# A change to a kernel

A Trainium2 kernel in Tile for eight cores. Each change is traced through the code before it is run; then its result is given, and at the end why.

## The inputs

From the reference program:

~~~python
D_MODEL = 1024
BATCH = 1
SEQ = 512
DEPTH = 2
RG_WIDTH = 1024
RG_BLOCKS = 16
RG_BLOCK_DIM = RG_WIDTH // RG_BLOCKS
CONV_WIDTH = 4
RG_C = 8.0
SB_HEADS = 8
SB_HEAD_DIM = 64
SB_WIDTH = SB_HEADS * SB_HEAD_DIM
FOX_HEADS = 8
FOX_HEAD_DIM = 64
FOX_WIDTH = FOX_HEADS * FOX_HEAD_DIM
N_BRANCHES = 3
D_FF = 2816
Q_BLOCK = 128
N_SUBLAYERS = 3
EPS = 1e-6
IN_SIZES = (RG_WIDTH, RG_WIDTH, 3 * SB_WIDTH, 3 * FOX_WIDTH, FOX_HEADS, N_BRANCHES * D_MODEL)
N_IN = sum(IN_SIZES)
kernel_name = "hybrid_rglru_stickbreak_fox_macaron_adaln"
~~~

The reference program's inputs, by name, type and shape, before any split over the cores:

~~~text
x: bfloat16 [1, 512, 1024]
c: bfloat16 [1, 1024]
ffn1_norm: bfloat16 [2, 1024]
ffn1_w1: bfloat16 [2, 1024, 2816]
ffn1_w3: bfloat16 [2, 1024, 2816]
ffn1_w2: bfloat16 [2, 2816, 1024]
mix_norm: bfloat16 [2, 1024]
w_in: bfloat16 [2, 1024, 8200]
conv_w: bfloat16 [2, 4, 1024]
conv_b: bfloat16 [2, 1024]
rg_wa: bfloat16 [2, 16, 64, 64]
rg_ba: bfloat16 [2, 1024]
rg_wx: bfloat16 [2, 16, 64, 64]
rg_bx: bfloat16 [2, 1024]
rg_lam: bfloat16 [2, 1024]
fox_bf: bfloat16 [2, 8]
merge_b: bfloat16 [2, 3072]
w_rg: bfloat16 [2, 1024, 1024]
w_sb: bfloat16 [2, 512, 1024]
w_fox: bfloat16 [2, 512, 1024]
w_o: bfloat16 [2, 1024, 1024]
ffn2_norm: bfloat16 [2, 1024]
ffn2_w1: bfloat16 [2, 1024, 2816]
ffn2_w3: bfloat16 [2, 1024, 2816]
ffn2_w2: bfloat16 [2, 2816, 1024]
ada_w: bfloat16 [2, 1024, 9216]
ada_b: bfloat16 [2, 9216]
final_norm: bfloat16 [1024]
final_ada_w: bfloat16 [1024, 2048]
final_ada_b: bfloat16 [2048]
~~~

## The kernel

This version passes the check below.

~~~python
import heapq
import numpy as np
import ml_dtypes
import concourse.bass as bass
import concourse.tile as tile
from concourse import mybir
BF = mybir.dt.bfloat16
F32 = mybir.dt.float32
FR = mybir.dt.float32r
AF = mybir.ActivationFunctionType
OP = mybir.AluOpType
AX = mybir.AxisListType
ET = mybir.EngineType
CORES = ("core_a", "core_b", "hbm")
GROUPS = [list(range(8))]
P = 128
NCH = 4
EPS = 1e-6
CUTS = [(0, 128), (128, 128), (256, 96)]
PE, ACT, DVE, POOL = "pe", "act", "dve", "pool"
MM = 0.064
URGENCY = [
    [-0.46, -0.22, 0.69, 2.51],
    [-0.51, -0.15, 1.09, 1.69],
    [1.23, 0.24, 2.35, 2.53],
    [2.84, 3.19, 3.67, 4.04],
    [4.09, 4.18, 4.56, -0.03],
    [9.38, 6.22, 2.91, 0.67],
    [5.89, 5.85, 7.38, 8.13],
]
KIND = {'qkpost': -1, 'gated': -1}
def input_shard_spec():
    c = CORES
    return {
        "c": (None, c),
        "ffn1_w1": (None, None, c),
        "ffn1_w3": (None, None, c),
        "ffn1_w2": (None, c, None),
        "conv_w": (None, None, c),
        "conv_b": (None, c),
        "rg_wa": (None, c, None, None),
        "rg_ba": (None, c),
        "rg_wx": (None, c, None, None),
        "rg_bx": (None, c),
        "rg_lam": (None, c),
        "fox_bf": (None, c),
        "w_rg": (None, None, c),
        "w_sb": (None, None, c),
        "w_fox": (None, None, c),
        "w_o": (None, c, None),
        "ffn2_w1": (None, None, c),
        "ffn2_w3": (None, None, c),
        "ffn2_w2": (None, c, None),
        "ada_w": (None, c, None),
        "final_ada_w": (c, None),
    }
class Weave:
    HOP = 0.13
    FILL = 0.2
    def __init__(self, banks):
        self.free = {PE: 0.0, ACT: 0.0, DVE: 0.0, POOL: 0.0}
        self.done = {}
        self.banks = [0.0] * banks
        self.streams = []
        self.end = 0.0
        self.cur = None
    def spawn(self, gen, at=None, pri=None):
        st = {"g": gen, "r": self.end if at is None else at, "q": None, "p": self.cur["p"] if pri is None else pri}
        self.streams.append(st)
        self.advance(st)
    def mark(self, key, lat=0.0):
        self.done[key] = self.end + self.HOP + lat
    def release(self, n=1):
        for _ in range(n):
            heapq.heappush(self.banks, self.end + self.HOP)
    def hold(self, n):
        for _ in range(n):
            heapq.heappop(self.banks)
    def advance(self, st):
        prev, self.cur = self.cur, st
        try:
            self._step(st)
        finally:
            self.cur = prev
    def _step(self, st):
        while True:
            try:
                q = next(st["g"])
            except StopIteration:
                self.streams.remove(st)
                return
            if q[0] == "wait":
                st["r"] = max(st["r"], self.end) + q[1]
                continue
            st["q"] = q
            return
    def run(self):
        while self.streams:
            best = None
            for i, st in enumerate(self.streams):
                q = st["q"]
                if q[0] == "need":
                    if q[1] not in self.done:
                        continue
                    key = (max(st["r"], self.done[q[1]]), -1, (), i)
                else:
                    if q[3] > len(self.banks):
                        continue
                    at = max(st["r"], self.free[q[1]])
                    if q[3]:
                        at = max(at, heapq.nsmallest(q[3], self.banks)[-1])
                    key = (at, q[4] + KIND.get(st["g"].__name__, 0), st["p"], i)
                if best is None or key < best[0]:
                    best = (key, st)
            assert best is not None, [s["q"] for s in self.streams]
            (start, *_), st = best
            q = st["q"]
            if q[0] == "need":
                st["r"] = start
                save, self.end = self.end, start
                self.advance(st)
                self.end = save
                continue
            self.end = start + q[2]
            self.free[q[1]] = self.end
            self.hold(q[3])
            if q[1] == PE:
                self.end += self.FILL
            st["r"] = self.end + self.HOP
            self.advance(st)
def seg(eng, cost, banks=0, prio=0):
    return ("seg", eng, cost, banks, prio)
def need(key):
    return ("need", key)
def delay(us):
    return ("wait", us)
def _consts():
    i = np.arange(P)
    ident = np.eye(P)
    negs = np.where(i[None, :] >= i[:, None], -1e30, 0.0)
    neg = np.where(i[None, :] > i[:, None], -1e30, 0.0)
    ones = np.ones((P, P))
    tri = np.where(i[:, None] <= i[None, :], 1.0, 0.0)
    sel = np.zeros((P, 2))
    sel[1, 0] = -1.0
    return np.concatenate([ident, negs, neg, ones, tri, sel], 1).astype(ml_dtypes.bfloat16)
def kernel(tc, ins, outs):
    nc = tc.nc
    pid = nc.sync.partition_id()
    gid = nc.gpsimd.partition_id()
    consts = nc.inline_tensor(_consts(), name="k_consts")
    from contextlib import ExitStack
    with ExitStack() as st:
        const = st.enter_context(tc.sbuf_pool(name="const", bufs=1))
        wt = st.enter_context(tc.sbuf_pool(name="wt", bufs=1))
        act = st.enter_context(tc.sbuf_pool(name="act", bufs=1))
        ps = st.enter_context(tc.psum_pool(name="ps", bufs=1))
        def bank(name):
            return ps.tile([P, 512], F32, tag="bank", bufs=8, name=name)
        K = const.tile([P, 642], BF, name="K")
        ident = K[:, 0:128]
        negs = K[:, 128:256]
        neg = K[:, 256:384]
        ones = K[:, 384:512]
        tri = K[:, 512:640]
        sel = K[:, 640:641]
        xin = const.tile([64, 1024], BF, name="xin")
        crow = const.tile([1, P], BF, name="crow")
        nc.scalar.dma_start(out=crow[:], in_=ins["c"][:, :])
        nc.scalar.dma_start(out=K[:], in_=consts[:, :])
        VR = 32
        vt = const.tile([VR, P], BF, name="vt")
        rows = {}
        nrow = [0]
        nc.vector.memset(vt[:], 0.0)
        vg = const.tile([48, P], BF, name="vg")
        vf = const.tile([24, P], BF, name="vf")
        vb = [const.tile([72, P], BF, name=f"vb{l}") for l in range(2)]
        latel = []
        def put(key, src, n, eng):
            rows[key] = nrow[0]
            o = nrow[0]
            d = eng.dma_start(out=vt[o:o + n, :], in_=src)
            if not latel:
                tc.add_manual_dep(d.ins, HM[NCH - 1, 0].ins.name,
                                  mybir.DependencyInfo(mybir.DependencyClass.Sync, mybir.DependencyReason.DATA),
                                  reason="late")
            latel.append(d)
            nrow[0] += n
        def rows8(ap):
            return ap.rearrange("(v f) -> v f", f=P)
        fbf = const.tile([1, 2], BF, name="fbf")
        for c in range(NCH):
            nc.gpsimd.dma_start(out=xin[c * 16:(c + 1) * 16, :],
                                in_=ins["x"][0].rearrange("(c r t) f -> (c r) t f", r=8, t=16)[bass.ds(gid + 8 * c, 1)].rearrange("o t f -> (o t) f"))
        def late_vecs():
            yield need(("hm", NCH - 1, 0))
            yield seg(POOL, 4.5)
            put("rg_lam", ins["rg_lam"][:, :], 2, nc.gpsimd)
            put("conv_w", ins["conv_w"].rearrange("l k f -> (l k) f"), 8, nc.gpsimd)
            put("conv_b", ins["conv_b"][:, :], 2, nc.gpsimd)
            put("rg_ba", ins["rg_ba"][:, :], 2, nc.gpsimd)
            put("rg_bx", ins["rg_bx"][:, :], 2, nc.gpsimd)
            nc.gpsimd.dma_start(out=fbf[:], in_=ins["fox_bf"].rearrange("l o -> o l"))
            nc.gpsimd.dma_start(out=vb[1][:], in_=rows8(ins["ada_b"][1]))
            nc.gpsimd.dma_start(out=vf[0:8, :], in_=rows8(ins["final_norm"]))
            nc.gpsimd.dma_start(out=vf[8:24, :], in_=rows8(ins["final_ada_b"]))
            put("merge_b", ins["merge_b"].rearrange("l (v s f) -> (l v) (s f)", v=3, s=8)[:, bass.ds(gid * P, P)], 6, nc.gpsimd)
            wv.mark(("late",), 2.0)
        wblk = const.tile([P, 2, 2, P], BF, name="wblk")
        nc.gpsimd.memset(wblk[:], 0.0)
        W = {}
        paced = []
        wv = Weave(8)
        clock = [1.2]
        window = [3.2]
        def wload(out, in_, kb, rate=0.28):
            d = nc.sync.dma_start(out=out, in_=in_)
            dur = kb / 1000.0 / rate
            tot = dur
            for prev, pd in reversed(paced):
                tot += pd
                if tot > window[0] and len(paced) >= 5:
                    tc.add_manual_dep(d.ins, prev.ins.name,
                                      mybir.DependencyInfo(mybir.DependencyClass.Sync, mybir.DependencyReason.DATA),
                                      reason="pace")
                    break
            paced.append((d, dur))
            clock[0] += dur * max(1.0, 2.6 / window[0])
            return clock[0] + 0.8
        ada = {}
        def load_ada(rnd, src, c0, nv):
            ada[rnd] = []
            for v in range(nv):
                t = wt.tile([P, 1024], BF, tag="ada", bufs=6, name=f"ada_{rnd}_{v}")
                e = wload(t[:], src[:, c0 + v * 1024:c0 + (v + 1) * 1024], 262)
                ada[rnd].append(t)
            wv.done["ada", rnd] = e
        def load_ffn(l, n):
            w13 = wt.tile([P, 8, 704], BF, tag="w13", bufs=2, name=f"w13_{l}_{n}")
            s1 = ins[f"ffn{n}_w1"][l].rearrange("(k p) c -> p k c", p=P)
            s3 = ins[f"ffn{n}_w3"][l].rearrange("(k p) c -> p k c", p=P)
            for kh in range(0, 8, 2):
                wload(w13[:, kh:kh + 2, 0:352], s1[:, kh:kh + 2, :], 180)
                e = wload(w13[:, kh:kh + 2, 352:704], s3[:, kh:kh + 2, :], 180)
            w2 = wt.tile([P, 3, 1024], BF, tag="w2", bufs=2, name=f"w2_{l}_{n}")
            s2 = ins[f"ffn{n}_w2"][l]
            for m in range(2):
                wload(w2[:, m, :], s2[m * P:(m + 1) * P, :], 262)
            wload(w2[0:96, 2, :], s2[256:352, :], 196)
            W["f", l, n] = (w13, w2)
            wv.done["w", "f", l, n] = e
        def load_mix(l):
            wi = wt.tile([P, 8, 1026], BF, tag=f"wi{l}", name=f"wi_{l}")
            src = ins["w_in"][l].rearrange("(k p) c -> p k c", p=P)
            pieces = [
                (386, 0, 128), (514, 1024, 128),
                (0, 3584, 64), (64, 2048, 64), (128, 4096, 64), (192, 2560, 64),
                (256, 4608, 64), (320, 3072, 64), (384, 5120, 1),
                (642, 5128, 128), (770, 6152, 128), (898, 7176, 128),
            ]
            for d, s, w in pieces:
                for kh in range(0, 8, 4 if w == 128 else 8):
                    ke = kh + (4 if w == 128 else 8)
                    e = wload(wi[:, kh:ke, d:d + w], src[:, kh:ke, bass.ds(pid * w + s, w)], 2.05 * w * (ke - kh) / 8, 0.175)
            wv.done["w", "m", l] = e
            wr = wt.tile([P, 8, P], BF, name=f"wr_{l}")
            for kh in range(0, 8, 4):
                wload(wr[:, kh:kh + 4], ins["w_rg"][l].rearrange("(k p) c -> p k c", p=P)[:, kh:kh + 4], 131, 0.175)
            wb = wt.tile([P, 8, P], BF, name=f"wb_{l}")
            wload(wb[0:64], ins["w_fox"][l].rearrange("(k p) c -> p k c", p=64), 131, 0.175)
            wload(wb[64:128], ins["w_sb"][l].rearrange("(k p) c -> p k c", p=64), 131, 0.175)
            wo = wt.tile([P, 1024], BF, name=f"wo_{l}")
            wload(wo[:], ins["w_o"][l], 262)
            W["m", l] = (wi, wr, wb, wo)
        load_ada(0, ins["ada_w"][0], 0, 3)
        load_ffn(0, 1)
        load_ada(1, ins["ada_w"][0], 3072, 3)
        for a, nm in ((0, "rg_wa"), (1, "rg_wx")):
            for b in range(2):
                wload(wblk[64 * b:64 * b + 64, :, a, 64 * b:64 * b + 64],
                      ins[nm][:, b].rearrange("l d e -> d l e"), 16)
        load_mix(0)
        window[0] = 2.4
        load_ada(2, ins["ada_w"][0], 6144, 3)
        load_ffn(0, 2)
        load_ada(3, ins["ada_w"][1], 0, 3)
        load_ffn(1, 1)
        load_ada(4, ins["ada_w"][1], 3072, 3)
        load_mix(1)
        load_ada(5, ins["ada_w"][1], 6144, 3)
        load_ffn(1, 2)
        load_ada(6, ins["final_ada_w"], 0, 2)
        half = const.tile([P, 1], F32, name="half")
        nc.vector.memset(half[:], -0.5)
        lnh = const.tile([P, 1], F32, name="lnh")
        nc.vector.memset(lnh[:], float(np.log(0.5)))
        cps = bank("cps")
        wv.hold(2)
        nc.tensor.matmul(cps[:, 0:1], lhsT=crow[:], rhs=ones[0:1, 0:1], start=True, stop=True)
        cact = const.tile([P, 1], BF, name="cact")
        ct = const.tile([P, 1], F32, name="ct")
        nc.scalar.activation(ct[:], cps[:, 0:1], AF.Tanh, scale=0.5)
        nc.vector.tensor_scalar(out=ct[:], in0=ct[:], scalar1=0.5, scalar2=0.5, op0=OP.mult, op1=OP.add)
        nc.vector.tensor_tensor(out=cact[:], in0=ct[:], in1=cps[:, 0:1], op=OP.mult)
        wv.release()
        xcur = [None] * NCH
        xps = bank("xps")
        def load_x():
            yield seg(PE, 0.3)
            for b in range(8):
                nc.tensor.matmul(xps[:, b * 64:(b + 1) * 64], lhsT=xin[:, b * P:(b + 1) * P], rhs=ident[0:64, 0:64], start=True, stop=True)
            xv = xps[:].rearrange("p (b c t) -> p c b t", b=8, c=4)
            for c in range(NCH):
                yield seg(DVE, 0.2)
                xcur[c] = act.tile([P, 8, 16], F32, tag=f"x{c}", bufs=2, name=f"x{c}")
                nc.vector.tensor_copy(xcur[c][:], xv[:, c])
                wv.mark(("x", c))
            wv.release()
        V = const.tile([P, VR], F32, name="V")
        VB = const.tile([P, 3, 72], F32, name="VB")
        def fetch_vecs():
            yield seg(ACT, 1.6)
            nc.scalar.dma_start(out=vb[0][:], in_=rows8(ins["ada_b"][0]))
            for i, nm in enumerate(("ffn1_norm", "mix_norm", "ffn2_norm")):
                nc.scalar.dma_start(out=vg[i * 16:(i + 1) * 16, :], in_=rows8(ins[nm].rearrange("l f -> (l f)")))
        def load_v(i, src, o=0, n=72):
            yield seg(PE, 0.1, 1)
            vps = bank("vps")
            nc.tensor.matmul(vps[:, 0:n], lhsT=src[:], rhs=ident[0:n, 0:n], start=True, stop=True)
            yield seg(DVE, 0.15)
            nc.vector.tensor_copy(VB[:, i, o:o + n], vps[:, 0:n])
            wv.release()
            wv.mark(("vb", i))
        def vec(key, i=0, n=1):
            o = rows[key] + i
            return V[:, o:o + n]
        onesr = const.tile([16, P], FR, name="onesr")
        nc.vector.tensor_copy(onesr[:], ones[0:16, :])
        hv = const.tile([P, 10], F32, name="hv")
        lv = const.tile([P, 5, 2], F32, name="lv")
        cs = lv[:, 4, :]
        cwd = const.tile([P, 8, P], BF, name="cwd")
        bfb = const.tile([P, 2], F32, name="bfb")
        def derived():
            yield need(("late",))
            yield seg(PE, 0.1, 1)
            vps = bank("vps2")
            nc.tensor.matmul(vps[:, 0:VR], lhsT=vt[:], rhs=ident[0:VR, 0:VR], start=True, stop=True)
            wv.spawn(load_v(1, vb[1]))
            wv.spawn(load_v(2, vf, 48, 24))
            yield seg(DVE, 1.8)
            nc.vector.tensor_copy(V[:], vps[:, 0:VR])
            wv.release()
            nc.vector.tensor_scalar(out=hv[:, 0:2], in0=vec("rg_ba", 0, 2), scalar1=0.5, scalar2=None, op0=OP.mult)
            nc.vector.tensor_scalar(out=hv[:, 2:4], in0=vec("rg_bx", 0, 2), scalar1=0.5, scalar2=None, op0=OP.mult)
            nc.vector.tensor_scalar(out=hv[:, 4:10], in0=vec("merge_b", 0, 6), scalar1=0.5, scalar2=None, op0=OP.mult)
            for j in range(8):
                nc.vector.tensor_scalar(out=cwd[:, j, :], in0=ident, scalar1=vec("conv_w", j), scalar2=None, op0=OP.mult)
            yield seg(ACT, 3.0)
            lam = vec("rg_lam", 0, 2)
            nc.scalar.activation(lv[:, 0, :], lam, AF.Abs)
            nc.scalar.activation(lv[:, 1, :], lv[:, 0, :], AF.Exp, scale=-1.0)
            nc.scalar.activation(lv[:, 2, :], lv[:, 1, :], AF.Ln, bias=1.0)
            yield seg(DVE, 0.4)
            nc.vector.tensor_scalar(out=lv[:, 3, :], in0=lam, scalar1=0.0, scalar2=None, op0=OP.min)
            nc.vector.tensor_tensor(out=lv[:, 3, :], in0=lv[:, 2, :], in1=lv[:, 3, :], op=OP.subtract)
            nc.vector.tensor_scalar(out=cs, in0=lv[:, 3, :], scalar1=-4.0, scalar2=None, op0=OP.mult)
            yield seg(PE, 0.1, 1)
            bps = bank("bps")
            nc.tensor.matmul(bps[:, 0:2], lhsT=ones[0:1, :], rhs=fbf[:], start=True, stop=True)
            yield seg(DVE, 0.1)
            nc.vector.tensor_copy(bfb[:], bps[:, 0:2])
            wv.release()
            wv.mark(("derived",))
        mod = const.tile([P, 7, 24], F32, name="mod")
        gsv = const.tile([P, 7, 8], F32, name="gsv")
        gtv = const.tile([P, 6, 8], F32, name="gtv")
        LANES = 24
        def ada_round(rnd, nv):
            yield need(("ada", rnd))
            yield need(("adago", rnd))
            yield seg(PE, 0.03 * nv * 8, 1)
            aps = bank("aps")
            for v, t in enumerate(ada[rnd]):
                for b in range(8):
                    nc.tensor.matmul(aps[:, v * 8 + b:v * 8 + b + 1], lhsT=t[:, b * P:(b + 1) * P], rhs=cact[:], start=True, stop=True)
            yield seg(DVE, 0.1)
            n = nv * 8
            snd = act.tile([P, 24], F32, tag="asnd", bufs=2, name="asnd")
            rcv = act.tile([P, 8, 24], F32, tag="arcv", bufs=2, name="arcv")
            nc.vector.tensor_copy(snd[:, 0:n], aps[:, 0:n])
            if n < 24:
                nc.vector.memset(snd[:, n:24], 0.0)
            wv.release()
            with tc.collective(replica_groups=GROUPS, shared_outs=[rcv[:]], sems=LANES if rnd == 0 else 1, stream="ada") as cc:
                r = cc.sems[0]
                inc = cc.remote_dma_broadcast_einops(rcv[:], snd[:], remote_sem=r, repeat="R p f -> S p R f")
                cc.wait_inc(r, inc, acquire=[rcv[:]])
            yield delay(2.2 if rnd == 0 else 4.5)
            l, k = divmod(rnd, 3)
            vi = 2 if l == 2 else l
            yield need(("vb", vi))
            yield need(("vb", 2))
            yield seg(DVE, 0.8)
            red = act.tile([P, 24], F32, tag="ared", bufs=2, name="ared")
            nc.vector.tensor_reduce(red[:, 0:n], rcv[:, :, 0:n].rearrange("p r v -> p v r"), axis=AX.X, op=OP.add)
            o = 56 if l == 2 else k * 24
            nc.vector.tensor_tensor(out=mod[:, rnd, 0:n], in0=red[:, 0:n], in1=VB[:, vi, o:o + n], op=OP.add)
            g0 = 48 if l == 2 else k * 16 + l * 8
            nc.vector.scalar_tensor_tensor(out=gsv[:, rnd, :], in0=mod[:, rnd, 8:16], scalar=1.0,
                                           in1=VB[:, 2, g0:g0 + 8], op0=OP.add, op1=OP.mult)
            if rnd < 6:
                gs = 0.5 if k == 1 else 0.25
                nc.vector.tensor_scalar(out=gtv[:, rnd, :], in0=mod[:, rnd, 16:24], scalar1=gs, scalar2=gs,
                                        op0=OP.mult, op1=OP.add)
            wv.mark(("mod", rnd))
        def over_tok(ap):
            return ap.unsqueeze(2).broadcast_to([P, 8, 16])
        def agl():
            return 3.0 if wv.end < 18 else 5.2 if wv.end < 28 else 2.0 if wv.end < 100 else 1.6
        def gather(c, src, tag, buf):
            dst = act.tile([P, 8, P], BF, tag=buf, bufs=2 if buf.startswith("hr") else 1, name=tag)
            with tc.collective(replica_groups=GROUPS, shared_outs=[dst[:]], sems=1, stream=tag) as cc:
                (r,) = cc.sems
                inc = cc.remote_dma_broadcast_einops(dst[:], src, remote_sem=r, repeat="R p f -> S p R f")
                cc.wait_inc(r, inc, acquire=[dst[:]])
            return dst
        def norm(c, s):
            x = xcur[c]
            yield seg(ACT, 0.2)
            sq = act.tile([P, P], BF, tag=f"sq{c}", name="sq")
            nc.scalar.activation(sq[:], x[:].rearrange("p b t -> p (b t)"), AF.Square)
            yield seg(PE, 0.25, 1)
            sp = bank("ssq")
            for b in range(8):
                nc.tensor.matmul(sp[0:16, 0:1], lhsT=sq[:, b * 16:(b + 1) * 16], rhs=ones[:, 0:1], start=b == 0, stop=b == 7)
            yield seg(DVE, 0.1)
            ms = act.tile([16, 2], F32, tag=f"ms{c}", bufs=2, name="ms")
            nc.vector.tensor_scalar(out=ms[:, 0:1], in0=sp[0:16, 0:1], scalar1=1.0 / 1024, scalar2=EPS, op0=OP.mult, op1=OP.add)
            wv.release()
            wv.spawn(scaled(c, s, x))
            yield seg(POOL, 0.5)
            nc.gpsimd.tensor_tensor(out=ms[:, 1:2], in0=ms[:, 0:1], in1=half[0:16, :], op=OP.pow)
            yield seg(DVE, 0.14)
            dg = act.tile([16, 16], FR, tag=f"dg{c}", name="dg")
            nc.vector.tensor_scalar(out=dg[:], in0=ident[0:16, 0:16], scalar1=ms[:, 1:2], scalar2=None, op0=OP.mult)
            yield seg(PE, MM, 1)
            rp = bank("rb")
            nc.tensor.matmul(rp[:, 0:16], lhsT=onesr[:], rhs=dg[:], start=True, stop=True)
            yield need(("xg", c, s))
            xg = XG[c, s]
            yield seg(DVE, 0.53)
            nc.vector.tensor_tensor(out=xg[:], in0=xg[:], in1=rp[:, 0:16].unsqueeze(1).broadcast_to([P, 8, 16]), op=OP.mult)
            hm = act.tile([P, 8, 16], BF, tag=f"hm{c}", bufs=2, name="hm")
            HM[c, s] = nc.vector.tensor_tensor(out=hm[:], in0=xg[:], in1=over_tok(mod[:, s, 0:8]), op=OP.add)
            wv.mark(("hm", c, s))
            wv.release()
            return hm
        XG = {}
        HM = {}
        def scaled(c, s, x):
            yield need(("mod", s))
            yield seg(DVE, 0.2)
            xg = act.tile([P, 8, 16], F32, tag=f"xg{c}", name="xg")
            nc.vector.tensor_tensor(out=xg[:], in0=x[:], in1=over_tok(gsv[:, s, :]), op=OP.mult)
            XG[c, s] = xg
            wv.mark(("xg", c, s))
        def evacuate(eng, out, in_, key):
            yield seg(eng, 0.65)
            if eng == ACT:
                nc.scalar.copy(out, in_)
            else:
                nc.vector.tensor_copy(out, in_)
            wv.release()
            wv.mark(key)
        def gated(eng, snd, pt, s, o2, key):
            yield need(("mod", s))
            yield seg(eng, 1.0 if eng == ACT else 0.6)
            if eng == ACT:
                for j in range(4):
                    b = 4 * o2 + j
                    nc.scalar.activation(snd[:, :, b, :], pt[:, j * P:(j + 1) * P].rearrange("p (s t) -> p s t", s=8), AF.Copy, scale=gtv[:, s, b:b + 1])
            else:
                nc.vector.tensor_tensor(out=snd[:, :, 4 * o2:4 * o2 + 4, :].rearrange("p s b t -> p b s t"),
                                        in0=pt[:].rearrange("p (b s t) -> p b s t", b=4, s=8),
                                        in1=gtv[:, s, 4 * o2:4 * o2 + 4].unsqueeze(2).unsqueeze(3).broadcast_to([P, 4, 8, 16]), op=OP.mult)
            wv.release()
            wv.mark(key)
        def scatter_update(c, s, emit, cost):
            snd = act.tile([P, 8, 8, 16], BF, tag=f"ps{c}", name="psnd")
            for o2 in range(2):
                yield seg(PE, 4 * cost, 1)
                pt = bank("down")
                for j in range(4):
                    emit(o2 * 4 + j, pt[:, j * P:(j + 1) * P])
                wv.spawn(gated((ACT, DVE)[o2], snd, pt, s, o2, ("ev", c, s, o2)))
            yield need(("ev", c, s, 0))
            yield need(("ev", c, s, 1))
            yield seg(POOL, 0.03)
            rcv = act.tile([P, 8, P], BF, tag=f"pr{c}", name="prcv")
            with tc.collective(replica_groups=GROUPS, shared_outs=[rcv[:]], sems=1, stream=f"p{c}") as cc:
                (r,) = cc.sems
                inc = cc.remote_dma_broadcast_einops(rcv[:], snd[:].rearrange("p s b t -> p s (b t)"), remote_sem=r, rearrange="R p S f -> S p R f")
                cc.wait_inc(r, inc, acquire=[rcv[:]])
            yield delay(agl())
            yield seg(PE, 8 * MM, 1)
            rs = bank("rs")
            for r_ in range(8):
                nc.tensor.matmul(rs[:, 0:P], lhsT=ident, rhs=rcv[:, r_, :], start=r_ == 0, stop=r_ == 7)
            yield seg(DVE, 0.25)
            xn = act.tile([P, 8, 16], F32, tag=f"x{c}", bufs=2, name=f"x{c}")
            nc.vector.tensor_tensor(out=xn[:].rearrange("p b t -> p (b t)"), in0=rs[:, 0:P], in1=xcur[c][:].rearrange("p b t -> p (b t)"), op=OP.add)
            wv.release()
            xcur[c] = xn
        def ffn_act(c, s, m, sz, pt, g):
            yield seg(ACT, 0.2)
            sl = act.tile([P, P], F32, tag=f"sl{c}", bufs=2, name="sl")
            nc.scalar.activation(sl[:sz], pt[:sz, 0:P], AF.Tanh, scale=0.5)
            yield seg(DVE, 0.53)
            nc.vector.scalar_tensor_tensor(out=sl[:sz], in0=sl[:sz], scalar=1.0, in1=pt[:sz, 0:P], op0=OP.add, op1=OP.mult)
            nc.vector.tensor_tensor(out=g[:sz, m, :], in0=pt[:sz, P:2 * P], in1=sl[:sz], op=OP.mult)
            wv.release()
            wv.mark(("g", c, s, m))
        def ffn(c, s, h):
            l, k = divmod(s, 3)
            n = 1 if k == 0 else 2
            w13, w2 = W["f", l, n]
            yield need(("w", "f", l, n))
            g = act.tile([P, 3, P], BF, tag=f"g{c}", name="g")
            for m, (o, sz) in enumerate(CUTS):
                yield seg(PE, 16 * MM, 1)
                pt = bank("up")
                for half_, off in ((0, 0), (1, 352)):
                    for kk in range(8):
                        nc.tensor.matmul(pt[:sz, half_ * P:(half_ + 1) * P], lhsT=w13[:, kk, off + o:off + o + sz],
                                         rhs=h[:, :, kk, :], start=kk == 0, stop=kk == 7)
                wv.spawn(ffn_act(c, s, m, sz, pt, g))
            for m in range(3):
                yield need(("g", c, s, m))
            def emit(o, dst):
                for m, (_, sz) in enumerate(CUTS):
                    nc.tensor.matmul(dst, lhsT=w2[:sz, m, o * P:(o + 1) * P], rhs=g[:sz, m, :], start=m == 0, stop=m == 2)
            yield from scatter_update(c, s, emit, 3 * MM)
        MX = {}
        def mixer_state(l):
            d = {}
            d["xr"] = act.tile([P, 3 + 512], BF, tag="xr", name=f"xr{l}")
            d["kT"] = act.tile([P, 512], FR, tag="kT", name=f"kT{l}")
            d["v"] = act.tile([P, 4, P], BF, tag="v", name=f"v{l}")
            d["cum"] = act.tile([2, 512], F32, tag="cum", name=f"cum{l}")
            d["cumb"] = act.tile([2, 512], BF, tag="cumb", name=f"cumb{l}")
            d["hs"] = act.tile([P, 512], F32, tag="hs", name=f"hs{l}")
            MX[l] = d
        def rg(c, l, prg):
            d = MX[l]
            t0 = c * P
            j2 = c % 2
            xr = d["xr"]
            if c >= 2:
                yield need(("rgd", l, c - 2))
            if c > 0:
                yield need(("xr", l, c - 1))
            yield seg(ACT, 0.2)
            nc.scalar.copy(xr[:, 3 + t0:3 + t0 + P], prg[:, 0:P])
            wv.mark(("xr", l, c))
            yield seg(PE, 4 * MM, 1)
            pc = bank("pc")
            for j in range(4):
                nc.tensor.matmul(pc[:, 0:P], lhsT=cwd[:, l * 4 + j, :], rhs=xr[:, t0 + j:t0 + j + P], start=j == 0, stop=j == 3)
            yield seg(ACT, 0.2)
            xa = act.tile([P, P], BF, tag=f"xa{j2}", name="xa")
            nc.scalar.activation(xa[:], pc[:, 0:P], AF.Identity, bias=vec("conv_b", l))
            wv.release()
            yield seg(PE, 2 * MM, 1)
            pri = bank("pri")
            for a in range(2):
                nc.tensor.matmul(pri[:, a * P:(a + 1) * P], lhsT=wblk[:, l, a, :], rhs=xa[:], start=True, stop=True)
            yield seg(ACT, 0.8)
            ri = act.tile([P, 2, P], F32, tag=f"ri{j2}", name="ri")
            nc.scalar.activation(ri[:, 0, :], pri[:, 0:P], AF.Tanh, bias=hv[:, l:l + 1], scale=0.5)
            a = act.tile([P, P], F32, tag=f"a{j2}", name="a")
            nc.scalar.activation(a[:], ri[:, 0, :], AF.Exp, scale=cs[:, l:l + 1], bias=cs[:, l:l + 1])
            nc.scalar.activation(ri[:, 1, :], pri[:, P:2 * P], AF.Tanh, bias=hv[:, 2 + l:3 + l], scale=0.5)
            wv.release()
            yield seg(DVE, 0.4)
            a2 = act.tile([P, P], F32, tag=f"a2{j2}", name="a2")
            nc.vector.scalar_tensor_tensor(out=a2[:], in0=a[:], scalar=float(np.float32(1 - 2.0 ** -24)), in1=a[:], op0=OP.min, op1=OP.mult)
            iu = act.tile([P, P], F32, tag=f"iu{j2}", name="iu")
            nc.vector.scalar_tensor_tensor(out=iu[:], in0=ri[:, 1, :], scalar=1.0, in1=xa[:], op0=OP.add, op1=OP.mult)
            yield need(("fexp", l, c))
            yield seg(ACT, 3.2)
            fv = MX["fv", l, c]
            nc.scalar.activation(fv[:, 2, :], fv[:, 1, :], AF.Ln, bias=1.0)
            nc.scalar.activation(a2[:], a2[:], AF.Ln, scale=-1.0, bias=1.0)
            nc.scalar.activation(a2[:], a2[:], AF.Exp, scale=0.5, bias=lnh[:])
            wv.mark(("fln", l, c), -1.5)
            wv.mark(("zsq", l, c))
            yield seg(DVE, 0.8)
            nc.vector.tensor_tensor(out=iu[:], in0=iu[:], in1=a2[:], op=OP.mult)
            hs = d["hs"]
            nc.vector.tensor_tensor_scan(hs[:, t0:t0 + P], a[:], iu[:], 0.0 if c == 0 else hs[:, t0 - 1:t0], OP.mult, OP.add)
            yield need(("gz", l, c))
            yield seg(DVE, 0.2)
            gz = MX["gz", l, c]
            ya = act.tile([P, P], BF, tag=f"ya{c}", name="ya")
            nc.vector.scalar_tensor_tensor(out=ya[:], in0=gz[:], scalar=0.5, in1=hs[:, t0:t0 + P], op0=OP.mult, op1=OP.mult)
            MX["yar", l, c] = gather(c, ya[:], f"ya{c}", f"hr{c}")
            wv.mark(("yar", l, c), agl())
            wv.mark(("rgd", l, c))
        def gelu(c, l, prg):
            j2 = c % 2
            if c >= 2:
                yield need(("rgd", l, c - 2))
            yield seg(ACT, 0.2)
            zsq = act.tile([P, P], F32, tag=f"zsq{j2}", name="zsq")
            nc.scalar.activation(zsq[:], prg[:, P:2 * P], AF.Square)
            yield seg(DVE, 0.2)
            zw = act.tile([P, P], F32, tag=f"zw{j2}", name="zw")
            nc.vector.scalar_tensor_tensor(out=zw[:], in0=zsq[:], scalar=1.0 / 0.044715, in1=prg[:, P:2 * P], op0=OP.add, op1=OP.mult)
            yield seg(ACT, 0.2)
            nc.scalar.activation(zsq[:], zw[:], AF.Tanh, scale=float(np.sqrt(2.0 / np.pi) * 0.044715))
            yield seg(DVE, 0.2)
            gz = act.tile([P, P], BF, tag=f"gz{j2}", name="gz")
            nc.vector.scalar_tensor_tensor(out=gz[:], in0=zsq[:], scalar=1.0, in1=prg[:, P:2 * P], op0=OP.add, op1=OP.mult)
            MX["gz", l, c] = gz
            yield need(("xr", l, c))
            yield seg(DVE, 0.0)
            wv.release()
            wv.mark(("gz", l, c))
        def fgate(c, l, pv):
            d = MX[l]
            t0 = c * P
            yield seg(DVE, 0.3)
            nc.vector.tensor_copy(d["v"][:, c, :], pv[:, 0:P])
            fv = act.tile([P, 5, 2], F32, tag=f"fv{c}", bufs=2, name="fv")
            MX["fv", l, c] = fv
            nc.vector.tensor_scalar(out=fv[:, 3, :], in0=pv[:, 128:130], scalar1=bfb[:, l:l + 1], scalar2=0.0, op0=OP.add, op1=OP.min)
            yield seg(ACT, 0.3)
            nc.scalar.activation(fv[:, 0, :], pv[:, 128:130], AF.Abs, bias=bfb[:, l:l + 1])
            nc.scalar.activation(fv[:, 1, :], fv[:, 0, :], AF.Exp, scale=-1.0)
            wv.release()
            wv.mark(("fexp", l, c))
            yield need(("fln", l, c))
            yield seg(DVE, 0.47)
            nc.vector.tensor_tensor(out=fv[:, 4, :], in0=fv[:, 2, :], in1=fv[:, 3, :], op=OP.subtract)
            hl = act.tile([P, 2, 2], BF, tag=f"hl{c}", bufs=2, name="hl")
            nc.vector.tensor_copy(hl[:, 0, :], fv[:, 4, :])
            nc.vector.tensor_tensor(out=hl[:, 1, :], in0=fv[:, 4, :], in1=hl[:, 0, :], op=OP.subtract)
            yield seg(PE, 0.14, 1)
            cp = bank("cum")
            for j in range(2):
                nc.tensor.matmul(cp[0:2, 0:P], lhsT=hl[:, j, :], rhs=tri, start=j == 0, stop=j == 1)
            if c > 0:
                yield need(("cum", l, c - 1))
            yield seg(DVE, 0.91)
            cum = d["cum"]
            nc.vector.tensor_scalar(out=cum[:, t0:t0 + P], in0=cp[0:2, 0:P], scalar1=0.0 if c == 0 else cum[:, t0 - 1:t0],
                                    scalar2=None, op0=OP.add)
            wv.release()
            chi = act.tile([2, P], BF, tag=f"chi{c}", name="chi")
            nc.vector.tensor_copy(chi[:], cum[:, t0:t0 + P])
            nc.vector.scalar_tensor_tensor(out=d["cumb"][:, t0:t0 + P], in0=chi[:], scalar=sel[0:2, :], in1=cum[:, t0:t0 + P],
                                           op0=OP.mult, op1=OP.add)
            wv.mark(("cum", l, c))
        def fox(c, l):
            d = MX[l]
            j2 = c % 2
            nk = (c + 1) * P
            q, ybc = MX["q", l, c], MX["ybc", l, c]
            kT, v = d["kT"], d["v"]
            yield need(("qk", l, c))
            if c >= 2:
                yield need(("fx", l, c - 2))
            yield need(("cum", l, c))
            yield seg(PE, 0.5 + 0.1 * c, 1)
            z = bank("zf")
            nc.tensor.matmul(z[:, 0:nk], lhsT=q[0:64, :], rhs=kT[0:64, 0:nk], start=True, stop=False)
            nc.tensor.matmul(z[:, 0:nk], lhsT=ones[0:2, :], rhs=d["cumb"][:, 0:nk], start=False, stop=False)
            nc.tensor.matmul(z[:, nk - P:nk], lhsT=ident, rhs=neg, start=False, stop=True)
            yield seg(DVE, 0.1 + nk / 960)
            mx = act.tile([P, 3], F32, tag=f"mx{c}", bufs=2, name="mx")
            nc.vector.reduce_max(mx[:, 0:1], z[:, 0:nk], axis=AX.X, negate=True)
            yield seg(ACT, 0.1 + nk / 1200)
            pr = act.tile([P, 512], BF, tag=f"prob{j2}", name="prob")
            nc.scalar.activation(pr[:, 0:nk], z[:, 0:nk], AF.Exp, bias=mx[:, 0:1], accum_out=mx[:, 1:2])
            wv.release()
            yield seg(DVE, 0.36)
            nc.vector.reciprocal(mx[:, 2:3], mx[:, 1:2])
            dr = act.tile([P, P], BF, tag=f"dr{j2}", name="dr")
            nc.vector.tensor_scalar(out=dr[:], in0=ident, scalar1=mx[:, 2:3], scalar2=None, op0=OP.mult)
            yield seg(PE, MM * (c + 1), 1)
            pT = bank("pT")
            for kt in range(c + 1):
                nc.tensor.matmul(pT[:, kt * P:(kt + 1) * P], lhsT=pr[:, kt * P:(kt + 1) * P], rhs=dr[:], start=True, stop=True)
            yield seg(DVE, 0.1 + nk / 960)
            pTs = act.tile([P, 512], BF, tag=f"pTs{j2}", name="pTs")
            nc.vector.tensor_copy(pTs[:, 0:nk], pT[:, 0:nk])
            wv.release()
            yield seg(PE, MM * (c + 1), 1)
            yf = bank("yf")
            for kt in range(c + 1):
                nc.tensor.matmul(yf[0:64, 0:P], lhsT=v[:, kt, 0:64], rhs=pTs[:, kt * P:(kt + 1) * P], start=kt == 0, stop=kt == c)
            wv.mark(("fx", l, c))
            yield seg(ACT, 0.2)
            nc.scalar.copy(ybc[0:64, :], yf[0:64, 0:P])
            wv.release()
            wv.mark(("fy", l, c))
        def stick(c, l):
            d = MX[l]
            j2 = c % 2
            nk = (c + 1) * P
            q, ybc = MX["q", l, c], MX["ybc", l, c]
            kT, v = d["kT"], d["v"]
            yield need(("qk", l, c))
            if c >= 2:
                yield need(("sk", l, c - 2))
            yield seg(PE, 0.3 + 0.05 * c, 1)
            z = bank("zs")
            nc.tensor.matmul(z[:, 0:nk], lhsT=q[64:128, :], rhs=kT[64:128, 0:nk], start=True, stop=False)
            nc.tensor.matmul(z[:, nk - P:nk], lhsT=ident, rhs=negs, start=False, stop=True)
            yield seg(ACT, 0.1 + nk / 1200)
            tz = act.tile([P, 512], F32, tag=f"tz{j2}", name="tz")
            nc.scalar.activation(tz[:, 0:nk], z[:, 0:nk], AF.Tanh, scale=0.5)
            wv.release()
            yield seg(DVE, 0.45 + nk * 3.6 / 960)
            kp = act.tile([P, 512], F32, tag=f"kp{j2}", name="kp")
            nc.vector.tensor_scalar(out=kp[:, 0:nk], in0=tz[:, 0:nk], scalar1=-0.5, scalar2=0.5, op0=OP.mult, op1=OP.add)
            S = act.tile([P, 520], F32, tag=f"S{j2}", name="S")
            nc.gpsimd.memset(S[:, nk:nk + 1], 1.0)
            nc.vector.tensor_tensor_scan(S[:, 0:nk][:, ::-1], kp[:, 0:nk][:, ::-1], kp[:, 0:nk][:, ::-1], 1.0, OP.mult, OP.bypass)
            w = act.tile([P, 512], BF, tag=f"w{j2}", name="w")
            nc.vector.scalar_tensor_tensor(out=w[:, 0:nk], in0=tz[:, 0:nk], scalar=1.0, in1=S[:, 1:nk + 1], op0=OP.add, op1=OP.mult)
            yield seg(PE, MM * (c + 1), 1)
            wT = bank("wT")
            for kt in range(c + 1):
                nc.tensor.matmul(wT[:, kt * P:(kt + 1) * P], lhsT=w[:, kt * P:(kt + 1) * P], rhs=ident, start=True, stop=True)
            yield seg(ACT, 0.1 + nk / 1200)
            wTs = act.tile([P, 512], BF, tag=f"wTs{j2}", name="wTs")
            nc.scalar.copy(wTs[:, 0:nk], wT[:, 0:nk])
            wv.release()
            yield seg(PE, MM * (c + 1), 1)
            ysb = bank("ysb")
            for kt in range(c + 1):
                nc.tensor.matmul(ysb[0:64, 0:P], lhsT=v[:, kt, 64:128], rhs=wTs[:, kt * P:(kt + 1) * P], start=kt == 0, stop=kt == c)
            wv.mark(("sk", l, c))
            yield seg(DVE, 0.2)
            nc.vector.tensor_scalar(out=ybc[64:128, :], in0=ysb[0:64, 0:P], scalar1=0.5, scalar2=None, op0=OP.mult)
            wv.release()
            wv.mark(("sy", l, c))
        def qkpost(c, l, pqk):
            d = MX[l]
            q = MX["q", l, c]
            yield seg(ACT, 0.2)
            nc.scalar.activation(q[:], pqk[:, 0:P], AF.Copy, scale=0.125)
            yield seg(DVE, 0.2)
            nc.vector.tensor_copy(d["kT"][:, c * P:(c + 1) * P], pqk[:, P:2 * P])
            wv.release()
            wv.mark(("qk", l, c))
        def packed(c, l, h):
            yield seg(POOL, 1.1)
            hk = act.tile([P, 8, P], BF, tag=f"ps{c}", name="hk")
            nc.gpsimd.tensor_copy(hk[:].rearrange("p k (r t) -> p r k t", t=16), h)
            MX["hk", l, c] = hk
            wv.mark(("hk", l, c))
        def gates(c, l, h):
            wi = W["m", l][0]
            gt = MX["gt", l, c]
            for b in range(3):
                yield seg(PE, 8 * MM, 1, 1)
                pm = bank("pm")
                for kk in range(8):
                    nc.tensor.matmul(pm[:, 0:P], lhsT=wi[:, kk, 642 + 128 * b:770 + 128 * b], rhs=h[:, :, kk, :], start=kk == 0, stop=kk == 7)
                yield seg(ACT, 0.2)
                nc.scalar.activation(gt[:, b, :], pm[:, 0:P], AF.Tanh, bias=hv[:, 4 + 3 * l + b:5 + 3 * l + b], scale=0.5)
                wv.release()
            wv.mark(("gt", l, c))
        def mixer(c, s, h):
            l = s // 3
            wi, wr, wb, wo = W["m", l]
            yield need(("derived",))
            yield need(("w", "m", l))
            if c == 0:
                if l > 0:
                    yield need(("mixed", l - 1, NCH - 1))
                yield seg(DVE, 0.2)
                mixer_state(l)
                nc.vector.memset(MX[l]["xr"][:, 0:3], 0.0)
                nc.vector.tensor_copy(wi[:, :, 385:386], wi[:, :, 384:385])
                wv.mark(("state", l))
            yield need(("state", l))
            def proj(dst, col, n=P):
                for kk in range(8):
                    nc.tensor.matmul(dst, lhsT=wi[:, kk, col:col + n], rhs=h[:, :, kk, :], start=kk == 0, stop=kk == 7)
            yield seg(PE, 16 * MM, 1)
            MX["q", l, c] = act.tile([P, P], FR, tag=f"q{c}", name="q")
            MX["ybc", l, c] = act.tile([P, P], BF, tag=f"ybc{c}", name="ybc")
            MX["gt", l, c] = act.tile([P, 3, P], BF, tag=f"gt{c}", name="gt")
            pqk = bank("pqk")
            proj(pqk[:, 0:P], 0)
            proj(pqk[:, P:2 * P], 128)
            wv.spawn(qkpost(c, l, pqk))
            wv.spawn(packed(c, l, h))
            yield seg(PE, 16 * MM, 1)
            prg = bank("prg")
            proj(prg[:, 0:P], 386)
            proj(prg[:, P:2 * P], 514)
            wv.spawn(rg(c, l, prg))
            wv.spawn(gelu(c, l, prg))
            yield need(("hk", l, c))
            yield seg(PE, 8 * MM, 1)
            pv = bank("pv")
            hk = MX["hk", l, c]
            for kk in range(8):
                nc.tensor.matmul(pv[:, 0:130], lhsT=hk[:, kk, :], rhs=wi[:, kk, 256:386], start=kk == 0, stop=kk == 7)
            wv.spawn(fgate(c, l, pv))
            wv.spawn(stick(c, l))
            wv.spawn(fox(c, l))
            wv.spawn(gates(c, l, h))
            yield need(("fy", l, c))
            yield need(("sy", l, c))
            yield seg(POOL, 0.03)
            ybr = gather(c, MX["ybc", l, c][:], f"yb{c}", f"ps{c}")
            yield need(("yar", l, c))
            yield need(("gt", l, c))
            gt = MX["gt", l, c]
            yar = MX["yar", l, c]
            yield seg(PE, 8 * MM, 1)
            pa = bank("pa")
            for kk in range(8):
                nc.tensor.matmul(pa[:, 0:P], lhsT=wr[:, kk, :], rhs=yar[:, kk, :], start=kk == 0, stop=kk == 7)
            yield delay(agl() - 0.6)
            yield seg(PE, 10 * MM, 2)
            pbf = bank("pbf")
            pbs = bank("pbs")
            for kk in range(8):
                nc.tensor.matmul(pbf[:, 0:P], lhsT=wb[0:64, kk, :], rhs=ybr[0:64, kk, :], start=kk == 0, stop=kk == 7)
                nc.tensor.matmul(pbs[:, 0:P], lhsT=wb[64:128, kk, :], rhs=ybr[64:128, kk, :], start=kk == 0, stop=kk == 7)
            yield seg(DVE, 1.0)
            m3 = act.tile([P, 3, P], BF, tag=f"m3{c}", name="m3")
            for j, src in enumerate((pa, pbs, pbf)):
                nc.vector.scalar_tensor_tensor(out=m3[:, j, :], in0=gt[:, j, :], scalar=1.0, in1=src[:, 0:P], op0=OP.add, op1=OP.mult)
            nc.vector.tensor_tensor(out=m3[:, 0, :], in0=m3[:, 0, :], in1=m3[:, 1, :], op=OP.add)
            mix = act.tile([P, P], BF, tag=f"mix{c}", name="mix")
            nc.vector.tensor_tensor(out=mix[:], in0=m3[:, 0, :], in1=m3[:, 2, :], op=OP.add)
            wv.release(3)
            def emit(o, dst):
                nc.tensor.matmul(dst, lhsT=wo[:, o * P:(o + 1) * P], rhs=mix[:], start=True, stop=True)
            wv.mark(("mixed", l, c))
            yield from scatter_update(c, s, emit, MM)
        def chunk(c):
            yield need(("x", c))
            for s in range(6):
                wv.cur["p"] = (URGENCY[s][c], c)
                hm = yield from norm(c, s)
                h = gather(c, hm[:].rearrange("p b t -> p (b t)"), f"hr{c}", f"hr{c}")
                h = h[:].rearrange("p r (b t) -> p r b t", t=16)
                yield delay(agl())
                if c == 0:
                    wv.mark(("adago", s + 1))
                yield from (mixer(c, s, h) if s % 3 == 1 else ffn(c, s, h))
            wv.cur["p"] = (URGENCY[6][c], c)
            hm = yield from norm(c, 6)
            osn = act.tile([16, 2, 512], BF, tag=f"ps{c}", name="osn")
            for o2 in range(2):
                yield seg(PE, 4 * MM, 1)
                tp = bank("oT")
                for j in range(4):
                    nc.tensor.matmul(tp[0:16, j * P:(j + 1) * P], lhsT=hm[:, o2 * 4 + j, :], rhs=ident, start=True, stop=True)
                wv.spawn(evacuate((DVE, ACT)[o2], osn[:, o2, :], tp[0:16, :], ("ev", c, 6, o2)))
            yield need(("ev", c, 6, 0))
            yield need(("ev", c, 6, 1))
            yield seg(POOL, 0.0)
            orc = wt.tile([P, 8, 1026], BF, tag=f"wi{c % 2}", name="orc")[0:16, :, 0:1024]
            with tc.collective(replica_groups=GROUPS, shared_outs=[orc], sems=1, stream=f"o{c}") as cc:
                (r,) = cc.sems
                inc = cc.remote_dma_broadcast_einops(orc, osn[:].rearrange("p a f -> p (a f)"), remote_sem=r, repeat="R p f -> S p R f")
                cc.wait_inc(r, inc, acquire=[orc])
            nc.sync.dma_start(out=outs[0][0, c * P:(c + 1) * P, :].rearrange("(r t) f -> t r f", t=16), in_=orc)
        with tc.manual_schedule(engines={ET.PE, ET.Activation, ET.DVE}):
            wv.done["adago", 0] = 0.0
            wv.end = 3.6
            wv.spawn(late_vecs(), pri=(0, 0), at=13.0)
            wv.spawn(fetch_vecs(), pri=(-1, 0), at=3.0)
            wv.spawn(load_x(), pri=(-1, 0), at=5.6)
            wv.spawn(load_v(0, vb[0]), pri=(-1, 1), at=5.0)
            wv.spawn(load_v(2, vg, 0, 48), pri=(-1, 1), at=5.0)
            wv.spawn(ada_round(0, 3), pri=(-1, 2))
            for c in range(NCH):
                wv.spawn(chunk(c), pri=(0, c))
            wv.spawn(derived(), pri=(0, 8), at=14.0)
            for rnd in range(1, 7):
                wv.spawn(ada_round(rnd, 3 if rnd < 6 else 2), pri=(-1, 9))
            wv.run()
~~~

## The check

Each version is built for the chip and then run in the instruction-level simulator with its race detector on. The run must end, and the outputs must be finite and agree with the reference within bounds. A version can fail by a data race, a semaphore race, a deadlock, NaN or inf, wrong values, a read of memory that it has not written, or a refusal by the build. The simulator fills memory that was never written with NaN and refuses most reads of bytes that still belong to an earlier tile. Tile gives a tile its slot at its first write; tiles of one tag take their slots in the order in which the code first writes them, while other ready work may be reordered; a deadlock over slots is found when the kernel is built.

## Change 1, to the kernel above

~~~diff
--- before.py
+++ after.py
@@ -235,7 +235,7 @@
                 t = wt.tile([P, 1024], BF, tag="ada", bufs=6, name=f"ada_{rnd}_{v}")
                 e = wload(t[:], src[:, c0 + v * 1024:c0 + (v + 1) * 1024], 262)
                 ada[rnd].append(t)
-            wv.done["ada", rnd] = e
+            wv.done["ada", rnd] = e + (6.0 if rnd else 0.0)
         def load_ffn(l, n):
             w13 = wt.tile([P, 8, 704], BF, tag="w13", bufs=2, name=f"w13_{l}_{n}")
             s1 = ins[f"ffn{n}_w1"][l].rearrange("(k p) c -> p k c", p=P)
@@ -829,7 +829,7 @@
             pa = bank("pa")
             for kk in range(8):
                 nc.tensor.matmul(pa[:, 0:P], lhsT=wr[:, kk, :], rhs=yar[:, kk, :], start=kk == 0, stop=kk == 7)
-            yield delay(agl() - 0.6)
+            yield delay(agl() - 0.2)
             yield seg(PE, 10 * MM, 2)
             pbf = bank("pbf")
             pbs = bank("pbs")
~~~

### Trace

1. The hunks.
   - Hunk 1: `wv.done["ada", rnd] = e + (6.0 if rnd else 0.0)` adds 6.0 to a key time for rounds 1 to 6. It touches no tile, bank, semaphore or shape.
   - Hunk 2: `yield delay(agl() - 0.2)` lengthens a modelled wait between the `pa` and the `pbf`/`pbs` matmuls by 0.4. No operand changes.

2. Both numbers live only in `Weave`, a planner that runs in Python and picks which generator emits next. No hardware wait comes from them. What can change is the instruction order on PE, ACT and DVE, which `tc.manual_schedule` covers. So the question is whether some new order reads before a write or makes a slot cycle.

3. Hunk 1, round 1 by hand. The clock starts at 1.2. Three ada pieces at 0.936 give 4.01, ffn(0,1) adds 7.71 for 11.72, and ada 1 adds 2.81 for 14.53, so e is 15.33. The new key is 21.33. PE takes 0.72, then come `FILL`, `HOP`, DVE 0.1, `yield delay(... 4.5)` and DVE 0.8. `mod 1` is marked no earlier than about 28.0, against about 22 before.

4. Can a consumer be emitted before `mod[:, 1]` is written? `scaled` has `yield need(("mod", s))` and `norm` has `yield need(("xg", c, s))`. `run` skips a need whose key is absent, and the mark follows the emission of the writes. That closes it.

5. Do the ada slots cycle? The tag has `bufs=6`, so ada 3 reuses round 1's slots and its load on the sync queue waits for round 1's matmuls. Behind it in the queue stand ffn(1,1), ada 4 and mix(1), whose readers belong to sublayers 3 and later. Every chunk reaches those only through `mod 1` and `mod 2`. The same holds for ada 4 over round 2, and for ada 5 and 6 over rounds 3 and 4. No PE instruction ahead of a round needs a load queued behind that round's release.

6. Do banks overflow or starve? `run` emits a bank-taking segment only if `q[3] > len(self.banks)` is false, and each `release` follows the emission of the bank's readers. At most eight are live in emission order. While `mod 1` is late, a chunk may hold `rb`, one bank each and at most four, while `ada_round` took its bank before the delay and released it. Nothing stalls there.

7. Are there order assumptions without a need? Yes: `rg` scans from `hs[:, t0 - 1:t0]` with needs on other chunks only on `("rgd", l, c - 2)` and `("xr", l, c - 1)`, and `stick` reads `kT[64:128, 0:nk]` after only `("qk", l, c)` and, for `c >= 2`, `("sk", l, c - 2)`. If chunk c overtook c-1, unwritten bytes would be read.

8. Could the later `mod 1` cause that? `agl()` falls from 5.2 to 2.0 at 28, so one chunk gathering at 27.9 and the next at 28.3 would swap. By step 3, `mod 1` is at least 28.04, and chunk 0's `hm` ends at about 28.9 or later. Every sublayer-1 gather is therefore planned past 28 with 2.0. The cliff is not straddled there.

9. The scatters of sublayer 0 might straddle it. PE needs about 4.6 per chunk (three times 1.02 plus two times 0.77), starting near 13.2. Rough planning puts the scatters near 20, 25, 29 to 30 and 33 to 34. Chunk 1 then resumes near 30.5 and chunk 2 near 31.5, with `URGENCY[1]` ascending (-0.51, -0.15, 1.09, 1.69) on ties. The gap is about one unit, and this is an estimate; order appears to hold.

10. Later rounds. The round 2 key moves to about 40.6, round 3 to about 52, round 5 to about 84. Each also waits for `adago`, so little or nothing moves for most. At 100 `agl()` drops only 0.4, less than the 0.53 DVE spacing of successive `hm`.

11. Hunk 2. `agl() - 0.2` is at least 1.4, so positive. `pa` stays held 0.4 longer; `pbf` and `pbs` need two more banks, and `release(3)` follows the last read. `ybr` was gathered with `cc.wait_inc(r, inc, acquire=[dst[:]])`, which Tile orders before the matmuls whatever the planned delay. It closes on that wait.

12. Weighing. No data, operand or semaphore changes; slots and banks stay consistent. The riskiest point is chunk order in the sublayer-1 mixer, where the unguarded `hs` and `kT` reads rely on it; ascending `URGENCY[1]` and a `mod 1` beyond 28 keep it. The forecast is a pass, with a small remaining chance of an unwritten read.

Verdict before the run: it passes the check (chance of passing: 87 in 100).

### Result

The version read memory that it had not written, or went out of bounds.

~~~text
concourse.bass_interp.WorkerFailure: Worker process crashed during simulation: 1 (exit code 1), 2 (exit code 1), 3 (exit code 1), 4 (exit code 1), 5 (exit code 1), 7 (exit code 1), 8 (exit code 1)
Worker 1 raised RuntimeError: Attempt to read data for sbuf tensor hs1_3357 (id: 409) accessed memory that's potentially conflicting with
- hs0_1057 (line 553, id: 143)
~~~

## Trying a fix

Step 7 found it: the `rg` scan reads `hs[:, t0 - 1:t0]` unordered. Worker 1's `hs1_3357` (id 409) is layer 1's tile; unwritten bytes still belong to `hs0_1057` (id 143). Likely sublayer 4, where `URGENCY[4]` favours chunk 3 and change 1 moves timing. Explicit needs must order chunks.

~~~diff
--- before.py
+++ after.py
@@ -597,8 +597,11 @@
             wv.mark(("fln", l, c), -1.5)
             wv.mark(("zsq", l, c))
+            if c > 0:
+                yield need(("hs", l, c - 1))
             yield seg(DVE, 0.8)
             nc.vector.tensor_tensor(out=iu[:], in0=iu[:], in1=a2[:], op=OP.mult)
             hs = d["hs"]
             nc.vector.tensor_tensor_scan(hs[:, t0:t0 + P], a[:], iu[:], 0.0 if c == 0 else hs[:, t0 - 1:t0], OP.mult, OP.add)
+            wv.mark(("hs", l, c))
             yield need(("gz", l, c))
             yield seg(DVE, 0.2)
@@ -670,5 +673,6 @@
             q, ybc = MX["q", l, c], MX["ybc", l, c]
             kT, v = d["kT"], d["v"]
-            yield need(("qk", l, c))
+            for p in range(c + 1):
+                yield need(("qk", l, p))
             if c >= 2:
                 yield need(("fx", l, c - 2))
@@ -713,5 +717,6 @@
             q, ybc = MX["q", l, c], MX["ybc", l, c]
             kT, v = d["kT"], d["v"]
-            yield need(("qk", l, c))
+            for p in range(c + 1):
+                yield need(("qk", l, p))
             if c >= 2:
                 yield need(("sk", l, c - 2))
@@ -740,4 +745,6 @@
             nc.scalar.copy(wTs[:, 0:nk], wT[:, 0:nk])
             wv.release()
+            for p in range(c + 1):
+                yield need(("fexp", l, p))
             yield seg(PE, MM * (c + 1), 1)
             ysb = bank("ysb")
@@ -783,5 +790,6 @@
             if c == 0:
                 if l > 0:
-                    yield need(("mixed", l - 1, NCH - 1))
+                    for p in range(NCH):
+                        yield need(("mixed", l - 1, p))
                 yield seg(DVE, 0.2)
                 mixer_state(l)
~~~

Each scan is now emitted after its predecessor's, `kT` reads after every `qk`, and `stick` reads `v` after every `fexp`; layer 1's state waits for all four `mixed` marks. The new needs point only to earlier chunks or the earlier layer, and the waiting streams hold none of the eight banks there, so no cycle should arise. What remains is the shifted order of other work, such as a bank shortage or a slot cycle that the first fault hid. A pass is likely. Chance of passing: 84 in 100.

The patched version passed the check.

The pass confirms that explicit order removes the refused read; the patched version was not run on a chip. Both hunks of change 1 stay, and the patch cures the fault. It orders more than `v` needs: in the plan `stick` also waits for the ACT segment that precedes the `fexp` mark, though the copy of `v` would do. The needs were not tested one by one; of them only `("hs", l, c - 1)` orders the scans. "The new needs point only to earlier chunks" is false: `range(c + 1)` includes chunk c's own `fexp`.

## Why change 1 failed

The rule comes from the code: a mark orders only the streams that ask for it, directly or through a chain of needs. `rg` asked for `("xr", l, c - 1)` and `("rgd", l, c - 2)`, neither of which follows chunk c-1's scan. Before the change, only a plan that happened to keep the scans in order protected the carry.

A chip would compute wrong values: the DVE queue is strict FIFO per the Trainium skill (TensorE), so the early scan takes layer 0's state as its carry (not run).

The trace in hindsight. Step 7 had the hole. Steps 8 and 9 then tested only the way into sublayer 1, where the priority row ascends throughout. Step 10 dismissed the rest with "little or nothing moves for most", and listed rounds 2, 3 and 5. Round 4, which feeds the layer-1 mixer, was skipped: its key recounts to about 63.3. That sublayer's row lets chunk 3 win ties over chunk 2; the message does not name the chunks that swapped. The second hunk also moves the end of layer 0's mixer, and so what follows it; step 11 looked only at the sign of the delay, the banks and the `ybr` wait.

Step 12 rests on "ascending `URGENCY[1]`", though that row is not the one in force when layer 1's scans are emitted. The printed `Weave` fixes the order, so running it on through s = 4 would have shown the swap. The patched version makes the scan order hold whatever that row says.

To carry over. When a change can move the planner's emission order, list each read of bytes that another stream writes with no `need`, direct or through a chain of needs, on that write, and check emission order in every layer, starting where the priority row is not ascending.
